# A change to a kernel

A Trainium2 kernel in raw Bass. Each change is traced through the code before it is run; then its result is given, and at the end why.

## The inputs

From the reference program:

~~~python
D_MODEL = 2048
BATCH = 1
SEQ = 512
DEPTH = 1
HG_WIDTH = 1024
HG_HEADS = 8
HG_HEAD_DIM = HG_WIDTH // HG_HEADS
HG_CHUNK = 32
RW_WIDTH = 1024
RW_HEAD_DIM = 64
RW_HEADS = RW_WIDTH // RW_HEAD_DIM
RW_DECAY_LORA = 64
RW_AAA_LORA = 64
RW_MV_LORA = 32
RW_GATE_LORA = 160
RW_SHIFT_WIDTH = 3 * RW_WIDTH + RW_DECAY_LORA + RW_AAA_LORA + RW_GATE_LORA
IN_WIDTH = 4 * HG_WIDTH + RW_SHIFT_WIDTH + 2 * D_MODEL
IN_SPLITS = (HG_WIDTH, 2 * HG_WIDTH, 3 * HG_WIDTH, 4 * HG_WIDTH,
             4 * HG_WIDTH + RW_SHIFT_WIDTH, 4 * HG_WIDTH + RW_SHIFT_WIDTH + D_MODEL)
RW_SPLITS = (RW_WIDTH, 2 * RW_WIDTH, 3 * RW_WIDTH, 3 * RW_WIDTH + RW_DECAY_LORA,
             3 * RW_WIDTH + RW_DECAY_LORA + RW_AAA_LORA)
N_GROUPS = 4
EXPERTS_PER_GROUP = 8
N_EXPERTS = N_GROUPS * EXPERTS_PER_GROUP
TOP_K_IN_GROUP = 2
D_EXPERT = 512
DISPATCH_BLOCK = 128
NORM_EPS = 1e-6
RW_GN_EPS = 64e-5
kernel_name = 'hybrid_hgrn2_rwkv7_hier_moe'
~~~

The reference program's inputs, by name, type and shape:

~~~text
x: float32 [1, 512, 2048]
norm_mix_w: float32 [1, 2048]
w_in: float32 [1, 2048, 11552]
hgrn_lb_raw: float32 [1, 1024]
hgrn_onorm_w: float32 [1, 128]
rw_mu: float32 [1, 3360]
rw_w0: float32 [1, 1024]
rw_w_up: float32 [1, 64, 1024]
rw_a0: float32 [1, 1024]
rw_a_up: float32 [1, 64, 1024]
rw_g_up: float32 [1, 160, 1024]
rw_k_k: float32 [1, 1024]
rw_k_a: float32 [1, 1024]
rw_r_k: float32 [1, 16, 64]
rw_ln_w: float32 [1, 1024]
rw_ln_b: float32 [1, 1024]
rw_v0: float32 [0, 1024]
rw_v_down: float32 [0, 1024, 32]
rw_v_up: float32 [0, 32, 1024]
w_branch_hg: float32 [1, 1024, 2048]
w_branch_rw: float32 [1, 1024, 2048]
w_out: float32 [1, 2048, 2048]
norm_ffn_w: float32 [1, 2048]
router_group_w: float32 [1, 2048, 4]
router_group_b: float32 [1, 4]
router_expert_w: float32 [1, 2048, 32]
router_expert_b: float32 [1, 32]
expert_w_gate: float32 [1, 32, 2048, 512]
expert_w_up: float32 [1, 32, 2048, 512]
expert_w_down: float32 [1, 32, 512, 2048]
final_norm_w: float32 [2048]
~~~

## The kernel

This version passes the check below. Parts that the changes do not touch are left out, as marked.

~~~python
from contextlib import ExitStack
import numpy as np
import concourse.bass as bass
from concourse import mybir
ALU = mybir.AluOpType
ACT = mybir.ActivationFunctionType
F32 = mybir.dt.float32
F32R = mybir.dt.float32r
BF16 = mybir.dt.bfloat16
I32 = mybir.dt.int32
U32 = mybir.dt.uint32
AX_X = mybir.AxisListType.X
P = 128
D = 2048
T = 512
# ... lines 16 to 20 left out
RW_CHUNK = 64
# ... lines 22 to 27 left out
SLOTS = 64
# ... lines 29 to 37 left out
CONST = {n: i for i, n in enumerate(
# ... lines 39 to 66 left out
class Memory:
    def __init__(self, nc, ctx):
        self.nc, self.ctx, self.sems = nc, ctx, []
# ... lines 70 to 74 left out
    def sb(self, name, shape, dt=F32):
        return self.ctx.enter_context(self.nc.sbuf_tensor(name, shape, dt))
# ... lines 77 to 82 left out
    def psum(self, name, shape, dt=F32):
        return self.ctx.enter_context(self.nc.psum_tensor(name, shape, dt))
    def sem(self, *names):
        s = [self.nc.alloc_semaphore(n) for n in names]
        self.sems += s
        return s[0] if len(s) == 1 else s
class Order:
    def __init__(self, eng, sem, base=0):
        self.eng, self.sem, self.base, self.n = eng, sem, base, 0
    def done(self, ins):
        self.n += 1
        ins.then_inc(self.sem, 1)
    def wait(self):
        self.eng.wait_ge(self.sem, self.base + self.n)
def wait_apart(eng, passed, sem, value):
    eng.wait_ge(sem, value)
    eng.sem_inc(passed, 1)
# ... lines 100 to 108 left out
def make_ring(mem, tag, sems, inner=(KT, P), depth=2):
# ... lines 110 to 121 left out
def ring_hi(act, ring, slot, m, turn):
    act.wait_ge(ring["raw_in"][slot], 16 * turn + 16)
    act.wait_ge(ring["unit_done"], m + 1)
    act.activation(ring["hi"][slot][:], ring["raw"][slot][:], ACT.Copy).then_inc(ring["hi_done"], 1)
def ring_lo(dve, ring, slot, m):
    dve.wait_ge(ring["hi_done"], m + 1)
    dve.tensor_tensor(ring["lo"][slot][:], ring["raw"][slot][:], ring["hi"][slot][:].bitcast(F32),
                      ALU.subtract).then_inc(ring["lo_done"], 1)
# ... lines 130 to 135 left out
def phase_norm(nc, io, keep):
    with ExitStack() as ctx:
        mem = Memory(nc, ctx)
        x_sb = mem.sb("x_sb", [P, TT, D])
        sq = mem.sb("x_square", [P, D])
        rows = mem.sb("param_rows", [P, P])
# ... lines 142 to 155 left out
        def _(sp):
# ... lines 157 to 160 left out
            sp.dma_start(keep["const"][:, 0:1, :], io["square_constants"][:, 0:1, :]).then_inc(const_in, 16)
            sp.wait_ge(zeroed, 1)
            mu = io["rw_mu"][0]
# ... lines 164 to 178 left out
        def _(act):
# ... lines 180 to 190 left out
            act.activation(ring["hi"][0][:], ring["raw"][0][:], ACT.Copy).then_inc(ring["hi_done"], 1)
            act.wait_ge(par_done, 1)
            for k in range(KT):
                act.wait_ge(turned, (TT - 1) * min(BANKS, KT) + k + 1 if k < BANKS else TT * k + TT)
                w = keep["par"][:, ROWS["norm_mix"][0] + k:ROWS["norm_mix"][0] + k + 1]
                act.activation(keep["xn_hi"][:, k, :], tr[k % BANKS][:], ACT.Copy, scale=w).then_inc(hi_done, 1)
            act.wait_ge(ring["raw_in"][1], 16)
            act.activation(ring["hi"][1][:], ring["raw"][1][:], ACT.Copy).then_inc(ring["hi_done"], 1)
        @block.vector
        def _(dve):
# ... lines 201 to 224 left out
            for k in range(KT):
                dve.wait_ge(hi_done, k + 1)
                w = keep["par"][:, ROWS["norm_mix"][0] + k:ROWS["norm_mix"][0] + k + 1]
                dve.scalar_tensor_tensor(keep["xn_lo"][:, k, :], tr[k % BANKS][:], w, keep["xn_hi"][:, k, :].bitcast(F32),
                                         ALU.mult, ALU.subtract).then_inc(lo_done, 1)
# ... lines 230 to 232 left out
        def _(pool):
            pool.wait_ge(ring["hi_done"], 1)
            pool.tensor_tensor(ring["lo"][0][:], ring["raw"][0][:], ring["hi"][0][:].bitcast(F32),
                               ALU.subtract).then_inc(ring["lo_done"], 1)
        @block.tensor
        def _(pe):
            ident = keep["const"][:, CONST["ident"], :]
            pe.wait_ge(const_in, 16)
            def turn(t, k):
                pe.transpose(tr[k % BANKS][:, t * P:(t + 1) * P], x_sb[:, t, k * P:(k + 1) * P], ident).then_inc(turned, 1)
# ... lines 243 to 247 left out
            pe.transpose(par_ps[:], rows[:], ident).then_inc(par_turned, 1)
# ... lines 249 to 266 left out
def store_split(pool, io, y, row, split, count, stored):
    pool.tensor_copy(y[:, 1, :], y[:, 0, :].bitcast(F32)).then_inc(split, 1)
    wait_apart(pool, io["pool_waits"], split, count + 1)
    pool.tensor_tensor(y[:, 0, :], y[:, 0, :].bitcast(F32), y[:, 1, :].bitcast(F32), ALU.subtract).then_inc(split, 1)
# ... lines 271 to 291 left out
def phase_hgrn(nc, io, keep, block, sems):
# ... lines 293 to 297 left out
    with ExitStack() as ctx:
        mem = Memory(nc, ctx)
# ... lines 300 to 302 left out
        tmp_f, tmp_q, f_sb, k_sb, logf, cum, dm, dl, q_sb = (
# ... lines 304 to 316 left out
        eps = mem.sb("hg_eps", [P, 1])
# ... lines 318 to 323 left out
        o_done, sq_ready, mean_done, rs_ready, y_ready, y_stored = sems.sem(
# ... lines 325 to 346 left out
        def _(pool):
# ... lines 348 to 351 left out
            pool.sem_inc(gate_free, 2)
            pool.sem_inc(y_free, 1)
            def head(i, last):
                for g in range(0 if last else HG_GATES):
# ... lines 356 to 359 left out
                    pool.sem_inc(gate_free, 1)
# ... lines 361 to 363 left out
                pool.sem_inc(y_free, 1)
# ... lines 365 to 368 left out
        def _(act):
            act.sem_inc(z_read[0], 1)
            act.wait_ge(const_ready, 2)
            def head(i, last):
# ... lines 373 to 379 left out
                for u in range(4 if last else UNITS):
# ... lines 381 to 384 left out
                    elif u == 1:
                        sigmoid(u, tmp_q[:]).then_inc(q_sigmoid, 1)
                        act.wait_ge(f_ready, i + 1)
                        act.activation(logf[:], f_sb[:], ACT.Ln).then_inc(logf_ready, 1)
# ... lines 389 to 399 left out
                    elif u == 2:
                        ring_used(act, ring, m + u)
                        act.activation(v_t[:], z[0][:], ACT.Copy).then_inc(z_read[0], 1)
                    elif u == 3:
                        act.wait_ge(turned, 2 * i + 1)
                        act.activation(v_tok[:], tr[0][:].rearrange("p (a b) -> p a b", b=P),
                                       ACT.Copy).then_inc(v_tok_ready, 1)
# ... lines 407 to 414 left out
                act.wait_ge(mean_done, i + 1)
                order.done(act.activation(rs[:], mn_ps[:], ACT.Ln, bias=eps[:], scale=1.0 / P))
                order.wait()
                act.activation(rs[:], rs[:], ACT.Exp, scale=-0.5).then_inc(rs_ready, 1)
# ... lines 419 to 421 left out
            def square(i):
                act.wait_ge(o_done, i + 1)
                act.activation(o_sq[:], o_ps[:], ACT.Square).then_inc(sq_ready, 1)
# ... lines 425 to 428 left out
        def _(dve):
            dve.sem_inc(ring["lo_done"], 2)
            dve.sem_inc(z_read[1], 1)
# ... lines 432 to 435 left out
            def head(i, last):
# ... lines 437 to 453 left out
                dve.tensor_tensor(chunks(dl, P), c[:, :, P - 1:P].to_broadcast([P, TT, P]), c,
                                  ALU.subtract).then_inc(decays_ready, 1)
# ... lines 456 to 494 left out
        def _(pe):
            pe.sem_inc(ring["unit_done"], 2)
            ident = keep["const"][:, CONST["ident"], :]
            def head(i, last):
                m = UNITS * i
                units = 4 if last else UNITS
                def dense(u, n):
                    if n == 0:
                        ring_ready(pe, ring, m + u)
                        pe.wait_ge(z_read[u % 2], UNITS // 2 * i + u // 2 + 1)
                    mm = dense_pass(pe, z[u % 2][:], ring, u % 2, keep["xn_hi"], keep["xn_lo"], n)
                    if n == PASSES * KT - 1:
                        mm.then_inc(ring["unit_done"], 1)
                at = [3 * PASSES * KT]
                def fill(upto):
                    for n in range(at[0], upto):
                        dense(n // (PASSES * KT), n % (PASSES * KT))
                    at[0] = upto
                for u in range(1, 3):
                    for n in range(PASSES * KT):
                        dense(u, n)
# ... lines 516 to 518 left out
                for t in range(TT):
                    mm = pe.transpose(tr[0][:, tile(t)], v_t[:, tile(t)], ident)
                mm.then_inc(turned, 1)
                pe.wait_ge(qk_ready, i + 1)
                for t in range(TT):
                    mm = pe.transpose(tr[1][:, tile(t)], k_last[:, tile(t)], ident)
# ... lines 525 to 554 left out
                pe.matmul(mn_ps[:], keep["const"][:, CONST["ones"], :], o_sq[:], start=True, stop=True).then_inc(mean_done, 1)
                if not last:
                    for n in range(PASSES * KT):
                        dense(UNITS, n)
# ... lines 559 to 561 left out
def rwkv_early(mem, sems):
    early = {
        "zc": [mem.sb(f"rw_zc{u}", [P, T + 1]) for u in range(3)],
        "low": [mem.sb(f"rw_low{u}", [P, T]) for u in range(3)],
        "cum": mem.sb("rw_cum", [P, T]),
        "reset": mem.sb("rw_reset", [P, T], BF16), "eps": mem.sb("rw_eps", [P, 1]),
# ... lines 568 to 572 left out
def phase_rwkv(nc, io, keep, block, sems, early):
    PAIRS = HEADS
    N_CHUNKS = T // RW_CHUNK
    LEVELS = (2, 4, 8, 16, 32)
    HALF = P // 2
# ... lines 578 to 583 left out
    DECAY = float(np.exp(-0.5))
    DVE_STEPS = 26
    ACT_STEPS = 2
    w_in = k_tiles(io["w_in"][0])
    with ExitStack() as ctx:
        mem = Memory(nc, ctx)
        ring, z, z_read = keep["ring"], keep["z"], keep["z_read"]
        twin = [mem.psum(f"rw_b{b}", [P, 2, T]) for b in range(3)]
        zc, low, cum, reset, eps, const_ready, w_wa, w_g1, w_g2 = (early[n] for n in (
            "zc", "low", "cum", "reset", "eps", "const_ready", "w_wa", "w_g1", "w_g2"))
        r, k, v, g, e_a, kk, sq, lw, cum_x, dl, e_cum, e_neg, kh, ba = (
            mem.sb("rw_" + n, [P, T]) for n in (
                "r", "k", "v", "g", "e_a", "kk", "sq", "lw", "cum_x", "dl", "e_cum", "e_neg", "kh", "ba"))
        bonus = k
        y_out = mem.sb("rw_y_out", [P, 2, T], F32R)
        gates, g_rs = (e_neg, e_cum, cum_x, dl), ba
        QUADS = N_CHUNKS // 2
        kb, kbd = (mem.sb("rw_" + n, [P, QUADS, 4, RW_CHUNK]) for n in ("kb", "kbd"))
        ar = mem.sb("rw_ar", [P, N_CHUNKS, 2, RW_CHUNK])
        vu = mem.sb("rw_vu", [P, N_CHUNKS, P])
        gs = mem.sb("rw_gs", [P, 2, N_CHUNKS, 3, RW_CHUNK])
        FOR_A, FOR_R, KB_TOK = range(3)
# ... lines 606 to 617 stand in the diff
        head_major = lambda b: b[:, :, 0:QUADS * RW_CHUNK].rearrange("p h (q t) -> p h q t", t=RW_CHUNK)
        chunked = lambda a: a[:].rearrange("p (c t) -> p c t", t=RW_CHUNK)
        of_chunk = lambda a: a[:].rearrange("p (q i) k -> p i q k", i=2)
        products_of = lambda b, j: b[:].rearrange("p i (q j t) -> p i q j t", j=2, t=RW_CHUNK)[:, :, :, j, :]
        dve_o, act_o, low_copied, low_ready = sems.sem("rw_dve_o", "rw_act_o", "low_copied", "low_ready")
        lora_in, lora_done, mixed = sems.sem("lora_in", "lora_done", "rw_mixed")
# ... lines 624 to 627 left out
            "tok_done", "tok_by_act", "tok_by_dve", "mats_done", "mats_ready")
        xm_ready, xtr_done, x_ready, t_done, t_ready, xmul_done = sems.sem(
            "xm_ready", "xtr_done", "x_ready", "t_done", "t_ready", "xmul_done")
        akv_done, e_done, carry_done, tail_by_act, tail_by_dve, s_done, s_ready = sems.sem(
# ... lines 632 to 639 stand in the diff
        BEFORE = BASE + FIRST + UNITS * (PAIRS - 1) + LAST_UNITS
        keep.update(ring_before=BEFORE, rw_gate_stored=gate_stored, rw_gates=16 * (HG_GATES * (PAIRS - 1) + LAST_UNITS),
                    rw_last_y=last_y, rw_y_stored=y_stored)
        def gate_rows(p, last):
# ... lines 644 to 646 left out
        def _(sp):
            for u in range(3):
                ring_load(sp, ring, u % 2, BASE + u, w_in[:, :, (LORA_COL, LORA_COL + P, LORA_COL + 288 - P)[u]:][:, :, 0:P])
            def lora(p, col):
                wait_apart(sp, ring["passed"], lora_done, 3 * p + 3)
                up = lambda w: w[:, bass.ds(col, P)]
                sp.dma_start(w_wa[0:HALF, :], up(io["rw_w_up"][0])).then_inc(lora_in, 16)
                sp.dma_start(w_wa[HALF:P, :], up(io["rw_a_up"][0])).then_inc(lora_in, 16)
                sp.dma_start(w_g1[:], up(io["rw_g_up"][0][0:P, :])).then_inc(lora_in, 16)
                sp.dma_start(w_g2[96:P, :], up(io["rw_g_up"][0][P:, :])).then_inc(lora_in, 16)
            def pair_units(p, q, last):
                cols = [] if last else [RW_COL + WIDTH * u + P * (p + 1) for u in range(3)]
                cols += [GATE_COL + P * row for row in gate_rows(p, last)]
                for u, col in enumerate(cols):
# ... lines 661 to 671 left out
        def _(pool):
            pool.sem_inc(y_free, 1)
            pool.sem_inc(gate_free, 1)
            def store(p, q, half, last):
# ... lines 676 to 689 left out
                pool.sem_inc(y_free, 1)
                pool.wait_ge(gate_stored, 16 * HG_GATES * (p + 1))
                pool.sem_inc(gate_free, 1)
# ... lines 693 to 698 left out
        def _(act):
            act.sem_inc(y_rs, 1)
            act.wait_ge(const_ready, 2)
            def copy_out(m, u, slot):
                ring_used(act, ring, BASE + m)
                act.activation(zc[u][:, 1:T + 1], z[slot][:], ACT.Copy).then_inc(z_read[slot], 1)
# ... lines 705 to 712 left out
            act.activation(low[0][0:HALF, :], low[0][0:HALF, :], ACT.Tanh).then_inc(low_ready, 1)
            act.wait_ge(low_copied, 3)
            for u in (1, 2):
                act.activation(low[u][:], low[u][:], ACT.Sigmoid).then_inc(low_ready, 1)
# ... lines 717 to 723 left out
            act.wait_ge(carry_zeroed, 1)
            def pair(p, q, half, last):
# ... lines 726 to 739 left out
                act.wait_ge(mixed, p + 4)
                act.activation(lw[:], twin[0][:, 0, :], ACT.Sigmoid, bias=cols[:, W0, :]).then_inc(w_a_ready, 1)
                act.wait_ge(kk_ready, p + 1)
                act.activation(sq[:], kk[:], ACT.Square).then_inc(kk_sq, 1)
                act.wait_ge(lora_done, 3 * p + 5)
                act.activation(e_a[:], twin[0][:, 1, :], ACT.Sigmoid, bias=cols[:, A0, :]).then_inc(w_a_ready, 1)
                act.wait_ge(lora_done, 3 * p + 6)
                act.activation(g[:], twin[1][:, 0, :], ACT.Copy).then_inc(g_ready, 1)
                act.wait_ge(kk_max, p + 1)
                order.done(act.activation(sq[:], sq[:], ACT.Ln))
                order.wait()
                act.activation(sq[:], sq[:], ACT.Exp, scale=-0.5).then_inc(kk_rs, 1)
                act.wait_ge(decays_ready, p + 1)
                act.wait_ge(gate_free, p + 1)
                act.activation(e_neg[:], cum[:], ACT.Exp, scale=DECAY)
                act.activation(e_cum[:], cum[:], ACT.Exp, scale=-DECAY)
                act.activation(g_last[:], chunked(cum)[:, :, RW_CHUNK - 1], ACT.Exp, scale=-DECAY)
                act.activation(cum_x[:], cum_x[:], ACT.Exp, scale=-DECAY)
                act.activation(dl[:], dl[:], ACT.Exp, scale=-DECAY).then_inc(exps_ready, 1)
                act.wait_ge(tok_done, 3 * p + 1)
                for i, rows in enumerate(halves):
                    act.activation(vu[rows, i:N_CHUNKS:2, :], twin[2][rows, 0, :].rearrange("p (q f) -> p q f", f=P),
                                   ACT.Copy).then_inc(tok_by_act, 1)
                act.wait_ge(tok_done, 3 * p + 2)
                act.activation(a_tok[:], twin[2][:, 1, :].rearrange("p (q f) -> p q f", f=P), ACT.Copy).then_inc(tok_by_act, 1)
# ... lines 765 to 768 left out
                for lv in range(len(LEVELS)):
                    act.wait_ge(xtr_done, 5 * p + lv + 1)
                    act.activation(x_tr[:], twin[0][:, 0, :].rearrange("p (q s) -> p q s", s=P), ACT.Copy).then_inc(x_ready, 1)
# ... lines 772 to 782 left out
                act.activation(vu[halves[1], 0:N_CHUNKS:2, :], twin[0][halves[1], 0, :].rearrange("p (q f) -> p q f", f=P),
                               ACT.Copy).then_inc(tail_by_act, 1)
                for h in range(2):
                    act.wait_ge(e_done, 2 * p + h + 1)
                    act.activation(gs[halves[0], h, 1:N_CHUNKS:2, FOR_R:, :],
                                   twin[1][halves[0], h, :].rearrange("p (q j t) -> p q j t", j=2, t=RW_CHUNK),
                                   ACT.Copy).then_inc(tail_by_act, 1)
                act.wait_ge(carry_done, p + 1)
                act.activation(of_chunk(carry)[halves[0], :, :, 0:HALF], products_of(twin[0], 1)[halves[0]], ACT.Copy
                               ).then_inc(tail_by_act, 1)
                if not last:
                    split(5)
                read_out(3)
                if last:
# ... lines 797 to 805 stand in the diff
                act.activation(g_rs[:], g_rs[:], ACT.Exp, scale=-0.5).then_inc(y_rs, 1)
                if not last:
                    read_out(4)
                assert order.n == ACT_STEPS
            with act.Fori(0, PAIRS // 2 - 1) as j:
                for q in range(2):
# ... lines 812 to 815 left out
        def _(dve):
            const = lambda n, half: keep["const"][:, CONST[n], RW_CHUNK * half:RW_CHUNK * half + RW_CHUNK]
            eight = lambda a, n: a.rearrange("p (a t) -> p a t", a=1).to_broadcast([P, 8, n])
            mask = eight(keep["const"][:, CONST["mask64"], :], P)
            ident64, step1 = (const("ident_step1", n) for n in range(2))
            steps = [const(*c) for c in (("step2_step4", 0), ("step2_step4", 1), ("step8_step16", 0), ("step8_step16", 1),
                                         ("step32", 0))]
            pairs_of = lambda a: a.rearrange("p (a b t) -> p a b t", a=1, b=1).to_broadcast([P, 2, QUADS, RW_CHUNK])
            dve.wait_ge(const_ready, 2)
            order0 = Order(dve, low_copied)
# ... lines 826 to 834 stand in the diff
            ring_lo(dve, ring, 0, BASE + 2)
            low_mix(1, 1, TURN + 2)
            ring_lo(dve, ring, 1, BASE + 3)
            low_mix(2, 0, TURN + 3)
# ... lines 839 to 841 left out
            def pair(p, q, half, last):
# ... lines 843 to 854 left out
                for src, dst, tmp, n in ((zc[0], r, cum, 0), (zc[1], k, lw, 1), (zc[2], v, dl, 2)):
                    order.done(tt(tmp[:], src[:, 0:T], src[:, 1:T + 1], ALU.subtract))
                order.wait()
                for src, dst, tmp, n in ((zc[0], r, cum, 0), (zc[1], k, lw, 1), (zc[2], v, dl, 2)):
# ... lines 859 to 861 left out
                ins.then_inc(mixed, 1)
# ... lines 863 to 865 left out
                order.done(dve.tensor_tensor_scan(cum[:], reset[:], lw[:], 0.0, ALU.mult, ALU.add))
                order.wait()
                order.done(tt(cum_x[:], cum[:], lw[:], ALU.subtract))
                cum_c = chunked(cum)
                tt(chunked(dl), cum_c[:, :, RW_CHUNK - 1:RW_CHUNK].to_broadcast([P, N_CHUNKS, RW_CHUNK]), cum_c,
                   ALU.subtract).then_inc(decays_ready, 1)
                dve.wait_ge(kk_sum, p + 1)
                dve.tensor_scalar(sq[:], twin[1][:, 1, :], 1e-12, None, ALU.max).then_inc(kk_max, 1)
# ... lines 874 to 878 left out
                order.done(dve.scalar_tensor_tensor(bonus[:], r[:], cols[:, R_K, :], kh[:], ALU.mult, ALU.mult))
                dve.wait_ge(kk_rs, p + 1)
                order.done(tt(kk[:], kk[:], sq[:], ALU.mult))
# ... lines 882 to 886 left out
                for i in range(2):
                    order.done(dve.scalar_tensor_tensor(at_turned[:, :, 1 - i, :], quads(kk)[:, :, i, :], -1.0,
# ... lines 889 to 897 left out
                dve.tensor_copy(gs[:, :, :, KB_TOK, :].rearrange("p h c k -> p c h k"),
                                twin[0][:].rearrange("p b (c h k) -> p (b c) h k", h=2, k=HALF)).then_inc(tok_by_dve, 1)
# ... lines 900 to 908 left out
                tt(every, every, eight(ident64, RW_CHUNK), ALU.add).then_inc(xm_ready, 1)
# ... lines 910 to 917 left out
                dve.tensor_copy(vu[halves[0], 1:N_CHUNKS:2, :], twin[0][halves[0], 1, :].rearrange("p (q f) -> p q f", f=P)
                                ).then_inc(tail_by_dve, 1)
                split(4)
                for h in range(2):
                    dve.wait_ge(e_done, 2 * p + h + 1)
                    dve.tensor_copy(gs[halves[1], h, 0:N_CHUNKS:2, FOR_R:, :],
                                    twin[2][halves[1], h, :].rearrange("p (q j t) -> p q j t", j=2, t=RW_CHUNK)
                                    ).then_inc(tail_by_dve, 1)
                dve.wait_ge(carry_done, p + 1)
                dve.tensor_copy(of_chunk(carry)[halves[1], :, :, HALF:P], products_of(twin[0], 1)[halves[1]]).then_inc(tail_by_dve, 1)
                r_at = ar[:].rearrange("p (q i) j t -> p i q j t", i=2)[:, :, :, 1, :]
                for h in (1, 0):
                    if h == 0:
                        dve.wait_ge(tail_by_act, ACT_TAIL * p + 4)
                    tt(r_at[halves[h]], r_at[halves[h]], products_of(twin[0], 0)[halves[h]], ALU.add).then_inc(tail_by_dve, 1)
                dve.wait_ge(s_done, (N_CHUNKS - 1) * p + 1)
                dve.tensor_copy(state[:, 1, :], twin[1][:, 1, 0:HALF]).then_inc(s_ready, 1)
                for c in range(1, N_CHUNKS - 1):
                    dve.wait_ge(s_done, (N_CHUNKS - 1) * p + c + 1)
                    dve.wait_ge(s_ready, (N_CHUNKS - 1) * p + c)
                    dve.scalar_tensor_tensor(state[:, c + 1, :], state[:, c, :], g_last[:, c:c + 1],
# ... lines 939 to 949 stand in the diff
                order.done(tt(y_mid[:], y_mid[:], bonus[:], ALU.add))
                order.wait()
                dve.wait_ge(y_free, p + 1)
                tt(y_out[:, 0, :].bitcast(F32), y_mid[:], g[:], ALU.mult).then_inc(y_ready, 1)
                if last:
                    y_f, y_hi = y_out[:, 0, :].bitcast(F32), keep["y_hi"][:, KT - 1, :]
                    ring_used(dve, ring, BEFORE - 1)
                    dve.wait_ge(y_ready, PAIRS)
                    dve.tensor_copy(y_hi, y_f).then_inc(last_hi, 1)
                    dve.wait_ge(last_hi, 1)
                    tt(keep["y_lo"][:, KT - 1, :], y_f, y_hi.bitcast(F32), ALU.subtract).then_inc(last_y, 1)
# ... lines 961 to 966 stand in the diff
            dve.wait_ge(z_read[1], TURN + 4)
            with dve.Fori(0, PAIRS // 2 - 1) as j:
                for q in range(2):
                    pair(2 * j + q, q, j, False)
# ... lines 971 to 973 left out
        def _(pe):
            ident = keep["const"][:, CONST["ident"], :]
            block64 = keep["const"][:, CONST["block64"], :]
            pe.sem_inc(lora_done, 3)
            def whole_unit(m, slot, count):
                ring_ready(pe, ring, BASE + m)
                pe.wait_ge(z_read[slot], TURN + count)
                for n in range(PASSES * KT):
                    mm = dense_pass(pe, z[slot][:], ring, slot, keep["xn_hi"], keep["xn_lo"], n)
                mm.then_inc(ring["unit_done"], 1)
# ... lines 984 to 989 stand in the diff
                at_n = [0]
                def hg_half(count):
                    for n in range(at_n[0] - total, min(at_n[0] - total + count, 2 * HG_HALF)):
                        merge_half(pe, keep, n // HG_HALF, n % HG_HALF)
                        at_n[0] += 1
                def dense(count):
                    own = min(count, max(total - at_n[0], 0))
                    if last:
                        hg_after = count - own
                    for _ in range(own):
                        u, n = at_n[0] // (PASSES * KT), at_n[0] % (PASSES * KT)
                        slot = (q + u) % 2
                        if n == 0:
                            ring_ready(pe, ring, unit0 + u)
                            pe.wait_ge(z_read[slot], TURN + UNITS * half + (FIRST + UNITS * q + u) // 2 + 1)
                        mm = dense_pass(pe, z[slot][:], ring, slot, keep["xn_hi"], keep["xn_lo"], n)
                        if n == PASSES * KT - 1:
                            mm.then_inc(ring["unit_done"], 1)
                        if last and u == LAST_UNITS - 1 and n == HG_HALF - 1:
                            mm.then_inc(keep["xn_half_used"], 1)
                        at_n[0] += 1
                    if last and hg_after:
# ... lines 1012 to 1017 stand in the diff
                pe.matmul(twin[1][:, 0, :], w_g1[:], low[1][:], start=True, stop=False)
                pe.matmul(twin[1][:, 0, :], w_g2[:], low[2][:], start=False, stop=True).then_inc(lora_done, 1)
# ... lines 1020 to 1030 stand in the diff
                mm.then_inc(tok_done, 1)
                chunk_rows = lambda a, c: a[:, c // 2, 2 * (c % 2):2 * (c % 2) + 2, :]
                for c in range(N_CHUNKS):
                    mm = pe.transpose(twin[0][:, c // 4, P * (c % 4):P * (c % 4) + P], chunk_rows(kbd, c), ident)
                mm.then_inc(tok_done, 1)
                dense(8)
                pe.wait_ge(g_ready, p + 1)
                pe.wait_ge(tok_by_dve, p + 1)
                for c in range(N_CHUNKS):
                    for h, rows in enumerate(halves):
# ... lines 1041 to 1045 left out
                quad = lambda c: slice(RW_CHUNK * (c // 2), RW_CHUNK * (c // 2) + RW_CHUNK)
                for c in range(N_CHUNKS):
                    for h, rows in enumerate(halves):
                        mm = pe.matmul(twin[2][halves[1 - c % 2], h, quad(c)], ar[rows, c, 0, :], kb[rows, c // 2, 1 + c % 2, :],
                                       start=True, stop=True, skip_group_check=True)
                mm.then_inc(mats_done, 1)
                dense(18)
                at_level = (6,) * len(LEVELS)
                for lv in range(len(LEVELS)):
                    pe.wait_ge(xm_ready, 6 * p + lv + 1)
                    for q4 in range(QUADS):
                        mm = pe.transpose(twin[0][:, 0, P * q4:P * q4 + P], x_mat[:, q4, :, :], ident)
                    mm.then_inc(xtr_done, 1)
                    wait_apart(pe, keep["pe_waits"], mats_ready, 2 * p + 2)
                    for c in range(N_CHUNKS):
                        q4, m = c // 2, 1 - c % 2
                        for h, rows in enumerate(halves):
                            mm = pe.matmul(twin[1][rows, m, quad(c)], gs[halves[m], h, c, FOR_A, :], x_mat[halves[m], q4, h, :],
                                           start=True, stop=True, skip_group_check=True)
                    mm.then_inc(t_done, 1)
                    dense(at_level[lv])
                    wait_apart(pe, keep["pe_waits"], t_ready, 5 * p + lv + 1)
                    wait_apart(pe, keep["pe_waits"], x_ready, 5 * p + lv + 1)
                    for c in range(N_CHUNKS):
                        q4, m = c // 2, 1 - c % 2
                        for h, rows in enumerate(halves):
                            mm = pe.matmul(twin[2][halves[m], h, quad(c)], x_tr[rows, q4, RW_CHUNK * m:RW_CHUNK * m + RW_CHUNK],
                                           tm[rows, m, q4, :], start=True, stop=True, skip_group_check=True)
                    mm.then_inc(xmul_done, 1)
                    dense(at_level[lv] if lv < len(LEVELS) - 1 else 0)
                head = lambda h: slice(HALF * h, HALF * h + HALF)
                of_q = lambda c, h: slice(P * (c // 2) + HALF * h, P * (c // 2) + HALF * h + HALF)
                for c in range(N_CHUNKS):
                    i, rows = c % 2, halves[c % 2]
                    for h in range(2):
                        mm = pe.matmul(twin[0][halves[1 - i], i, of_q(c, h)], gs[rows, h, c, FOR_A, :], vu[rows, c, head(h)],
                                       start=True, stop=True, skip_group_check=True)
                mm.then_inc(akv_done, 1)
                dense(4)
                wait_apart(pe, keep["pe_waits"], xm_ready, 6 * p + 6)
                for h in range(2):
                    for c in range(N_CHUNKS):
                        q4, m = c // 2, 1 - c % 2
                        mm = pe.matmul(twin[1 + m][halves[m], h, P * q4:P * q4 + P], x_mat[halves[m], q4, h, :],
                                       gs[halves[m], h, c, FOR_R:, :], start=True, stop=True, skip_group_check=True)
                    mm.then_inc(e_done, 1)
                dense(6)
                wait_apart(pe, keep["pe_waits"], tail_by_act, ACT_TAIL * p + 3)
                wait_apart(pe, keep["pe_waits"], tail_by_dve, DVE_TAIL * p + 3)
                for c in range(N_CHUNKS):
                    q4, m = c // 2, 1 - c % 2
                    for h, rows in enumerate(halves):
                        mm = pe.matmul(twin[0][rows, c % 2, P * q4:P * q4 + P], a_tok[halves[m], q4, head(h)],
                                       gs[halves[m], h, c, FOR_R:, :], start=True, stop=True, skip_group_check=True)
                mm.then_inc(carry_done, 1)
                for c in range(N_CHUNKS - 1):
                    for h, rows in enumerate(halves):
                        mm = pe.matmul(twin[1][rows, 1, HALF * c:HALF * c + HALF], gs[:, h, c, KB_TOK, :], vu[:, c, head(h)],
                                       start=(c == 0), stop=(c == 0), skip_group_check=True)
                mm.then_inc(s_done, 1)
                for c in range(N_CHUNKS):
                    for h, rows in enumerate(halves):
                        pe.matmul(twin[2][rows, h, RW_CHUNK * c:RW_CHUNK * c + RW_CHUNK], vu[:, c, head(h)], gs[:, h, c, FOR_R, :],
                                  start=(c == 0), stop=(c == 0), skip_group_check=True)
                dense(2)
                wait_apart(pe, keep["pe_waits"], tail_by_act, ACT_TAIL * p + 4)
                wait_apart(pe, keep["pe_waits"], tail_by_dve, DVE_TAIL * p + 4)
                for c in range(1, N_CHUNKS - 1):
                    pe.wait_ge(s_ready, (N_CHUNKS - 1) * p + c)
                    pe.matmul(twin[1][:, 1, HALF * c:HALF * c + HALF], carry[:, c, :], state[:, c, :], start=False, stop=True,
                              skip_group_check=True).then_inc(s_done, 1)
                    dense(3)
                wait_apart(pe, keep["pe_waits"], tail_by_dve, DVE_TAIL * p + 6)
                wait_apart(pe, keep["pe_waits"], s_ready, (N_CHUNKS - 1) * (p + 1))
                for c in range(1, N_CHUNKS):
                    for h, rows in enumerate(halves):
                        mm = pe.matmul(twin[2][rows, h, RW_CHUNK * c:RW_CHUNK * c + RW_CHUNK], state[rows, c, :], ar[rows, c, 1, :],
                                       start=False, stop=True, skip_group_check=True)
# ... lines 1124 to 1133 stand in the diff
                for q in range(2):
                    pair(2 * j + q, q, j, False)
            for q in range(2):
                pair(PAIRS - 2 + q, q, PAIRS // 2 - 1, q == 1)
def merge_slot(f):
    return (f + 1) % 2
def merge_hi(act, keep, f):
# ... lines 1141 to 1144 left out
    act.activation(ring["hi"][slot][:], ring["raw"][slot][:], ACT.Copy).then_inc(ring["hi_done"], 1)
# ... lines 1146 to 1154 left out
def phase_merge(nc, io, keep, block, sems):
# ... lines 1156 to 1160 left out
    with ExitStack() as ctx:
        mem = Memory(nc, ctx)
# ... lines 1163 to 1165 left out
        part_h, part_r, merged = keep["low"]
        out_a, out_b, z_rw = (mem.psum(n, [P, 2, T]) for n in ("mg_out_a", "mg_out_b", "mg_z_rw"))
# ... lines 1168 to 1175 left out
        keep.update(branch_parts=parts, h_squares_done=squares, h_ready=h_ready)
# ... lines 1177 to 1235 left out
        def _(act):
            def hi(f, slot, turn):
                act.wait_ge(ring["raw_in"][slot], 16 * ((BEFORE + 1 - slot) // 2) + 32 * turn + 32)
                act.wait_ge(ring["unit_done"], BEFORE + f + 1)
                act.activation(ring["hi"][slot][:], ring["raw"][slot][:], ACT.Copy).then_inc(ring["hi_done"], 1)
            with act.Fori(0, half) as j:
                for q in range(2):
# ... lines 1243 to 1245 left out
                    act.activation(one(m_hi, f), merged[:], ACT.Copy).then_inc(sum_hi, 1)
            act.sem_inc(squares, 1)
# ... lines 1248 to 1257 left out
        def _(dve):
            dve.wait_ge(keep["rw_gate_stored"], keep["rw_gates"])
            with dve.Fori(0, half) as j:
                for q in range(2):
# ... lines 1262 to 1270 left out
                    dve.tensor_tensor(one(m_lo, f), merged[:], one(m_hi, f).bitcast(F32), ALU.subtract).then_inc(sum_lo, 1)
            dve.wait_ge(parts, KT)
            dve.sem_inc(branches_done, 1)
# ... lines 1274 to 1285 left out
        def _(pe):
# ... lines 1287 to 1303 left out
            for j in range(N_OUT):
                out = banks[j % 2]
                for kq in range(4):
# ... lines 1307 to 1325 left out
                    else:
                        pe.wait_ge(group_done, 4 * j + 4)
                        pe.sem_inc(ring["unit_done"], 1)
# ... lines 1329 to 1337 left out
def route_loads(sp, io, keep):
    pre, router_in = keep["pre"], keep["router_in"]
    sp.wait_ge(keep["branch_parts"], KT)
    for part, key in ((slice(0, N_GROUPS), "router_group"), (slice(N_GROUPS, N_GROUPS + N_EXPERTS), "router_expert")):
        sp.dma_start(pre["w_router"][:, :, part], k_tiles(io[key + "_w"][0])).then_inc(router_in, 16)
        n = part.stop - part.start
        sp.dma_start(pre["bias"][:, part], io[key + "_b"].to_broadcast([P, n])).then_inc(router_in, 16)
    sp.dma_start(pre["places"], io["square_constants"][:, len(CONST), :]).then_inc(router_in, 16)
    sp.dma_start(pre["w_perm"][:].rearrange("p (n j) -> p n j", j=4),
                 io["norm_ffn_w"].rearrange("a (n p j) -> p (a n) j", p=P, j=4)).then_inc(router_in, 16)
def route_consts(dve, keep):
    pre, made = keep["pre"], Order(dve, keep["const_made"], keep["params_made"])
    ramp, ident = keep["const"][:, CONST["ramp"], :], keep["const"][:, CONST["ident"], :]
# ... lines 1351 to 1383 left out
        def sb(self, name, shape, dt=F32):
            self.words += -(-int(np.prod(shape[1:])) // 32) * 32
            return np.empty(shape, np.uint8)
# ... lines 1387 to 1406 left out
    both = mem.sb("ex_x", [P, D])
# ... lines 1408 to 1413 left out
def phase_route(nc, io, keep, block, mem, sems):
    NL = N_GROUPS + N_EXPERTS
# ... lines 1416 to 1418 left out
    bank = keep["banks"]
    pre = keep["pre"]
    w_r, bias, fold, lg_t, ones_e, limits, ramp_late, from_middle, evens, value, empty, ceiling, slots, expert_slot = (pre[n] for n in (
# ... lines 1422 to 1435 left out
    keep.update(rs_slot=rs_slot, rs_table=rs_table, wt_table=wt_table, tok_f=tok_f)
# ... lines 1437 to 1440 left out
        keep[key] = [[keep[key][0], mem.sb(f"ex_{key}0b", [P, 4, D_EXPERT])], [keep[key][1], second(n)]] + [[w, w] for w in keep[key][2:]]
# ... lines 1442 to 1472 left out
    low, high = slice(0, NL), slice(P // 2, P // 2 + NL)
# ... lines 1474 to 1478 left out
    after = lambda eng, name: eng.wait_ge(dve_o, at[name])
# ... lines 1480 to 1500 left out
        order = Order(dve, dve_o)
        tt, ts, stt = dve.tensor_tensor, dve.tensor_scalar, dve.scalar_tensor_tensor
# ... lines 1503 to 1606 left out
        order = keep["route_order"]
        tt, ts, stt = dve.tensor_tensor, dve.tensor_scalar, dve.scalar_tensor_tensor
# ... lines 1609 to 1654 left out
        order = keep["route_order"]
# ... lines 1656 to 1666 left out
    def _(act):
        def copy(k):
# ... lines 1669 to 1671 left out
            act.activation(h_t[k % 4], turn_ps[k % 4], ACT.Copy).then_inc(h_t_ready, 1)
# ... lines 1673 to 1679 left out
        act.activation(lg_t[low, :], lgt_ps[low, :], ACT.Copy).then_inc(lgt_read, 1)
# ... lines 1681 to 1686 left out
    def _(pe):
        ident, ones = keep["const"][:, CONST["ident"], :], keep["const"][:, CONST["ones"], :]
# ... lines 1689 to 1731 left out
    def tables(pe):
        ident = keep["const"][:, CONST["ident"], :]
# ... lines 1734 to 1738 left out
        pe.matmul(expert_ps, of_expert[:], ident, start=True, stop=True, skip_group_check=True).then_inc(pe_done, 1)
# ... lines 1740 to 1745 left out
def phase_experts(nc, io, keep, block, mem, sems):
# ... lines 1747 to 1758 left out
    h, xg, w_perm, bank = keep["h"], keep["xg"], keep["pre"]["w_perm"], keep["banks"]
# ... lines 1760 to 1771 left out
    low, high = slice(0, SLOTS), slice(SLOTS, P)
    halves = (low, high)
# ... lines 1774 to 1791 left out
    def _(dve):
        def copy_one(s, turned):
            for g in range(2):
                dve.wait_ge(x_turned, turned + g + 1)
                scale = w_perm[:, 8 * g:8 * g + 8].rearrange("p (k a) -> p k a", a=1).to_broadcast([P, 8, SLOTS])
                dve.tensor_tensor(x_t[:, 8 * g:8 * g + 8, halves[s]], x_one[g], scale, ALU.mult).then_inc(x_ready, 1)
        def copy_two(turned):
            for g in range(4):
                dve.wait_ge(x_turned, turned + g + 1)
                scale = w_perm[:, 4 * g:4 * g + 4].rearrange("p (k a) -> p k a", a=1).to_broadcast([P, 4, P])
                dve.tensor_tensor(x_t[:, 4 * g:4 * g + 4, :], x_two[g], scale, ALU.mult).then_inc(x_ready, 1)
# ... lines 1803 to 1817 left out
        def pair(i, first):
# ... lines 1819 to 1835 left out
            for c in range(2):
                dve.wait_ge(y_hi_done, i + c + 1)
                dve.tensor_tensor(by_c(y_lo, c), by_c(y, c), by_c(y_hi, c).bitcast(F32), ALU.subtract).then_inc(y_lo_done, 1)
# ... lines 1839 to 1844 left out
        order = Order(dve, dve_o)
# ... lines 1846 to 1937 left out
    def _(act):
        keep["route_exps"](act)
        n_blocks = blocks(act)
        def one(b, i, u, first):
            act.wait_ge(product_done, b + 1)
            act.activation(sig[low, :], gate_up[low, :], ACT.Sigmoid, scale=rs[u][low, :]).then_inc(sig_ready, 1)
            act.wait_ge(h_turned, b + 1)
            act.activation(h_t, h_ps, ACT.Copy).then_inc(h_ready, 1)
# ... lines 1946 to 1948 left out
            for c in range(2):
                act.wait_ge(down_done, 2 * b + c + 1)
                for k, part in enumerate(halves):
                    f = HALF_D * k + D_EXPERT * c
                    act.activation(y[halves[u], f:f + D_EXPERT], down_ps[c][part, :], ACT.Copy,
                                   scale=w_slot[part, :]).then_inc(y_read, 1)
                if u == 1:
                    act.wait_ge(y_read, 4 * b + 2 * c + 6)
                    act.activation(by_c(y_hi, c), by_c(y, c), ACT.Copy).then_inc(y_hi_done, 1)
# ... lines 1958 to 1964 left out
        for c in range(2):
            for t in range(TT):
# ... lines 1967 to 1971 left out
                act.activation(two(junk), two(h[:, t, :]), ACT.Square, accum_out=parts[:, c, t:t + 1]).then_inc(squared, 1)
# ... lines 1973 to 1977 left out
    def _(pe):
# ... lines 1979 to 1981 left out
        pe.sem_inc(unit_used, 2 * UNITS)
        pe.sem_inc(y_read, 4)
        pe.sem_inc(spread_done, SPREAD)
        pe.sem_inc(added, SPREAD)
        pe.sem_inc(y_lo_done, 1)
# ... lines 1987 to 2104 left out
def phase_trunk(nc, io, keep, trunk):
    with ExitStack() as ctx:
        mem, tiles = Memory(nc, ctx), Memory(nc, trunk)
# ... lines 2108 to 2119 left out
        def _(pool):
# ... lines 2121 to 2127 left out
            pool.memset(reset[:].rearrange("p (c t) -> p c t", t=RW_CHUNK)[:, :, 0:1], 0.0).then_inc(ready, 1)
# ... lines 2129 to 2140 left out
        mem = Memory(nc, ctx)
        keep = {
            "par": mem.sb("par", [P, P]), "one_ka": mem.sb("one_minus_k_a", [P, HEADS]),
            "lb": mem.sb("lb", [P, 4, HEADS]), "weights": mem.sb("weights", [P, 2, TT]),
            "pool_waits": mem.sem("pool_waits_passed"), "pe_waits": mem.sem("pe_waits_passed"),
        }
# ... lines 2147 to 2183 left out
~~~

## The check

Each version is built for the chip and then run in the instruction-level simulator with its race detector on. The run must end, and the outputs must be finite and agree with the reference within bounds. A version can fail by a data race, a semaphore race, a deadlock, NaN or inf, wrong values, a read of memory that it has not written, or a refusal by the build. The simulator fills memory that was never written with NaN and refuses most reads of bytes that still belong to an earlier tile.

## Change 1, to the kernel above

~~~diff
--- before.py
+++ after.py
@@ -606,12 +606,13 @@
         a_tok = mem.sb("rw_a_tok", [P, QUADS, P])
         tm = mem.sb("rw_tm", [P, 2, QUADS, RW_CHUNK])
         carry = mem.sb("rw_carry", [P, N_CHUNKS, P])
+        center = mem.sb("rw_center", [P, P])
         x_mat = mem.sb("rw_x_mat", [P, QUADS, 2, RW_CHUNK])
         x_tr = mem.sb("rw_x_tr", [P, QUADS, P])
         state = tm[:].rearrange("p i q t -> p (i q) t")
         g_last = mem.sb("rw_g_last", [P, N_CHUNKS])
         cols, one_ka, mus = mem.sb("rw_cols", [P, 7, 1]), mem.sb("rw_one_ka", [P, 1, 1]), mem.sb("rw_mus", [P, 3, 1])
-        y_sb, y_mid, at_turned = cum, lw, lw[:].rearrange("p (q i t) -> p q i t", i=2, t=RW_CHUNK)
+        mixed_z, y_mid, at_turned = cum, lw, lw[:].rearrange("p (q i t) -> p q i t", i=2, t=RW_CHUNK)
         halves = (slice(0, HALF), slice(HALF, P))
         W0, A0, K_K, K_A, R_K, LN_W, LN_B = range(7)
         quads = lambda a: a[:].rearrange("p (q i t) -> p q i t", i=2, t=RW_CHUNK)
@@ -632,8 +633,8 @@
             "akv_done", "e_done", "carry_done", "tail_by_act", "tail_by_dve", "s_done", "rw_s_ready")
         ACT_TAIL, DVE_TAIL = 4, 6
         carry_zeroed = sems.sem("carry_zeroed")
-        y_done, y_copied, mean_done, y_centered, y_sq, var_done, y_rs, bonus_sum = sems.sem(
-            "rw_y_done", "y_copied", "rw_mean_done", "y_centered", "y_sq", "rw_var_done", "y_rs", "bonus_sum")
+        y_done, y_sq, var_done, y_rs, bonus_sum, bonus_read = sems.sem(
+            "rw_y_done", "y_sq", "rw_var_done", "y_rs", "bonus_sum", "bonus_read")
         y_ready, y_stored, y_free, y_split = sems.sem("rw_y_ready", "rw_y_stored", "rw_y_free", "rw_y_split")
         last_hi, last_y = sems.sem("rw_last_y_hi", "rw_last_y")
         gate_stored, gate_free = sems.sem("rw_gate_stored", "rw_gate_free")
@@ -797,9 +798,7 @@
                     merge_hi(act, keep, 1)
                 act.wait_ge(y_done, p + 1)
                 for h, rows in enumerate(halves):
-                    act.activation(y_sb[rows, :], twin[2][rows, h, :], ACT.Copy).then_inc(y_copied, 1)
-                act.wait_ge(y_centered, p + 1)
-                act.activation(sq[:], y_mid[:], ACT.Square).then_inc(y_sq, 1)
+                    act.activation(sq[rows, :], twin[2][rows, h, :], ACT.Square).then_inc(y_sq, 1)
                 act.wait_ge(var_done, p + 1)
                 order.done(act.activation(g_rs[:], twin[0][:, 1, :], ACT.Ln, bias=eps[:], scale=1.0 / HALF))
                 order.wait()
@@ -826,9 +825,9 @@
             mu = keep["par"][:, ROWS["mu_wa"][0]:ROWS["mu_wa"][0] + 3]
             def low_mix(u, slot, count):
                 dve.wait_ge(z_read[slot], count)
-                dve.tensor_tensor(y_sb[:], zc[u][:, 0:T], zc[u][:, 1:T + 1], ALU.subtract).then_inc(mixed, 1)
+                dve.tensor_tensor(mixed_z[:], zc[u][:, 0:T], zc[u][:, 1:T + 1], ALU.subtract).then_inc(mixed, 1)
                 dve.wait_ge(mixed, u + 1)
-                order0.done(dve.scalar_tensor_tensor(low[u][:], y_sb[:], mu[:, u:u + 1], zc[u][:, 1:T + 1], ALU.mult, ALU.add))
+                order0.done(dve.scalar_tensor_tensor(low[u][:], mixed_z[:], mu[:, u:u + 1], zc[u][:, 1:T + 1], ALU.mult, ALU.add))
                 order0.wait()
             ring_lo(dve, ring, 1, BASE + 1)
             low_mix(0, 0, TURN + 2)
@@ -939,11 +938,11 @@
                                              twin[1][:, 1, HALF * c:HALF * c + HALF], ALU.mult, ALU.add).then_inc(s_ready, 1)
                 split(5)
                 dve.wait_ge(bonus_sum, p + 1)
-                order.done(tt(bonus[:], twin[1][:, 0, :], v[:], ALU.mult))
-                dve.wait_ge(mean_done, p + 1)
-                dve.scalar_tensor_tensor(y_mid[:], twin[0][:, 0, :], -1.0 / HALF, y_sb[:], ALU.mult, ALU.add).then_inc(y_centered, 1)
+                tt(bonus[:], twin[1][:, 0, :], v[:], ALU.mult).then_inc(bonus_read, 1)
+                dve.wait_ge(bonus_read, p + 2)
                 dve.wait_ge(y_rs, p + 2)
-                order.done(tt(y_mid[:], y_mid[:], g_rs[:], ALU.mult))
+                for h, rows in enumerate(halves):
+                    order.done(tt(y_mid[rows, :], twin[2][rows, h, :], g_rs[rows, :], ALU.mult))
                 order.wait()
                 order.done(dve.tensor_scalar(y_mid[:], y_mid[:], cols[:, LN_W, :], cols[:, LN_B, :], ALU.mult, ALU.add))
                 order.wait()
@@ -961,6 +960,9 @@
                 assert order.n == DVE_STEPS, order.n
             dve.wait_ge(keep["hg_gate_free"], HG_GATES * HEADS)
             dve.wait_ge(keep["hg_y_free"], HEADS + 1)
+            dve.scalar_tensor_tensor(center[:], keep["const"][:, CONST["block64"], :], -1.0 / HALF,
+                                     keep["const"][:, CONST["ident"], :], ALU.mult, ALU.add)
+            dve.sem_inc(bonus_read, 1)
             dve.memset(carry[:], 0.0).then_inc(carry_zeroed, 1)
             dve.wait_ge(carry_zeroed, 1)
             dve.wait_ge(z_read[0], TURN + 4)
@@ -984,6 +986,7 @@
             for m in range(FIRST):
                 whole_unit(m, m % 2, m // 2 + 1)
             pe.wait_ge(keep["hg_y_ready"], HEADS)
+            pe.wait_ge(carry_zeroed, 1)
             def pair(p, q, half, last):
                 unit0 = BASE + FIRST + UNITS * p
                 total = PASSES * KT * (LAST_UNITS if last else UNITS)
@@ -1012,6 +1015,7 @@
                         hg_half(hg_after)
                 pe.wait_ge(lora_in, 64 * p + 64)
                 pe.wait_ge(low_ready, 3)
+                pe.wait_ge(bonus_read, p + 1)
                 pe.wait_ge(y_rs, p + 1)
                 pe.matmul(twin[0][:, 0, :], w_wa[0:HALF, :], low[0][0:HALF, :], start=True, stop=True).then_inc(lora_done, 1)
                 pe.matmul(twin[0][:, 1, :], w_wa[HALF:P, :], low[0][HALF:P, :], start=True, stop=True).then_inc(lora_done, 1)
@@ -1020,11 +1024,12 @@
                 dense(42)
                 pe.wait_ge(kk_sq, p + 1)
                 pe.matmul(twin[1][:, 1, :], block64, sq[:], start=True, stop=True).then_inc(kk_sum, 1)
-                dense(45)
+                dense(47)
                 pe.wait_ge(operands_ready, 2 * p + 2)
                 pe.wait_ge(w_a_ready, 2 * p + 2)
                 for q4 in range(QUADS):
-                    mm = pe.transpose(twin[2][:, 0, P * q4:P * q4 + P], v[:, P * q4:P * q4 + P], ident)
+                    mm = pe.matmul(twin[2][:, 0, P * q4:P * q4 + P], v[:, P * q4:P * q4 + P], center[:], start=True, stop=True,
+                                   skip_group_check=True)
                 mm.then_inc(tok_done, 1)
                 for q4 in range(QUADS):
                     mm = pe.transpose(twin[2][:, 1, P * q4:P * q4 + P], lw[:, P * q4:P * q4 + P], ident)
@@ -1124,10 +1129,7 @@
                 mm.then_inc(y_done, 1)
                 pe.matmul(twin[1][:, 0, :], block64, bonus[:], start=True, stop=True).then_inc(bonus_sum, 1)
                 dense(12)
-                pe.wait_ge(y_copied, 2 * p + 2)
-                pe.matmul(twin[0][:, 0, :], block64, y_sb[:], start=True, stop=True).then_inc(mean_done, 1)
-                dense(12)
-                pe.wait_ge(y_sq, p + 1)
+                pe.wait_ge(y_sq, 2 * p + 2)
                 pe.matmul(twin[0][:, 1, :], block64, sq[:], start=True, stop=True).then_inc(var_done, 1)
                 dense(total)
             with pe.Fori(0, PAIRS // 2 - 1) as j:
~~~

### Trace

1. Hunks in order.
 - New SBUF tile `center` [128,128] fp32, 512 bytes per partition. `y_sb` becomes `mixed_z`, still an alias of `cum`.
 - Semaphores `y_copied`, `mean_done`, `y_centered` go; `bonus_read` comes.
 - ACT: the two copies out of `twin[2]` become two Squares into `sq`, each incrementing `y_sq`; the wait on `y_centered` goes.
 - DVE prologue: rename in `low_mix`.
 - DVE tail: `bonus` increments `bonus_read`; the centring op goes; the scale reads `twin[2]` by halves.
 - DVE setup: builds `center`, then `sem_inc(bonus_read, 1)`.
 - PE: wait on `carry_zeroed`; wait on `bonus_read`; `dense(45)` to `dense(47)`; v transposes become matmuls by `center`; mean matmul and one `dense(12)` go; `y_sq` target is now 2p+2.

2. Does centring v centre y? `center` = ident − block64/64. `pe.matmul(out, v[:, tokens], center[:])` gives v.T @ center, token-major v with each 64-channel head mean removed. Every later y term is linear in `vu`: `akv` uses `vu` and its result is copied back into `vu`, the state matmul has `vu` as moving operand, and y uses `vu` or `state`. The removed op subtracted block64·y/64, which confirms block64 as ones. The `bonus` uses `v[:]`, uncentred, as before. The algebra holds, and `scale=1.0 / HALF` turns the sum of squares into the variance.

3. Is `center` ready? DVE writes it, then `memset(carry).then_inc(carry_zeroed, 1)`. The Trainium skill (PSUM) states that the VectorE queue is strict FIFO and that an attached increment fires on completion, so `carry_zeroed` = 1 follows both writes. PE waits for it before pair 0. Its inputs in `const` were loaded in `phase_norm`, before this block. Its bytes follow the waits on `hg_gate_free` and `hg_y_free`, the same gate that lets `carry` overlay old tiles.

4. Does the PE wait on `carry_zeroed` close a cycle? DVE reaches the memset after its low mixes and the two hg counts. The low mixes need units from `whole_unit`, all issued before the new wait. The hg counts come from the pool, from stores of the earlier phase. The DVE waits for z_read TURN + 4 follow the memset. No printed dependency needs pair 0 on PE.

5. `bonus_read` by hand. Setup gives 1. At p=0, PE needs 1, DVE's bonus product makes 2, DVE waits p+2 = 2. At p=1, PE needs 2, DVE makes 3. At p=7, PE needs 8 and DVE makes 9. The early sequencer increment does not publish `center`; it only opens the first use. The new PE wait matters: `twin[1][:, 0, :]` is rewritten by the g matmul in the next pair, and `y_rs` no longer implies that DVE read the bonus sum.

6. Steps counter. Removed: one `order.done` on bonus. The y scale goes from one to two. Net 0, so `DVE_STEPS = 26` and its assertion stand. The bonus read-after-write at `tt(y_mid, y_mid, bonus)` is closed by DVE's own wait on `bonus_read`; the two halves by `order.wait()`.

7. `y_sq`: two increments per pair, 2 at p=0, 16 at p=7; PE waits 2p+2. Each Square reads rows of half h from bank h of `twin[2]`, after `y_done`. `sq` was already written at this place, well after the kk reads.

8. `twin[2]` now lives longer. DVE reads it after `y_rs` p+2, which follows both Squares through `y_sq`, `var_done`, Ln and Exp, so ACT and DVE do not share a bank at once. The next PE write there is the v matmul of the next pair, after `operands_ready` 2p+4, an increment that DVE makes after its `order.wait()` on these reads. `twin[0]` bank 1, read by Ln, is kept by PE's wait for `y_rs`. One PSUM input and one SBUF input at equal start partitions are legal.

9. Removed waits. PE loses `y_copied`; its role passes to `y_sq`. DVE loses `mean_done`; nothing else used `twin[0]` bank 0 there. The next lora matmuls write both `twin[0]` banks after `y_rs`. The var matmul follows PE's `tail_by_dve` wait for 6p+6 and `tail_by_act` wait for 4p+4, so the carry products have been read.

10. Dense counts. Old cumulative: 42, 87, 95, then 113 after the 18; new: 42, 89, 97, 115. With 48 steps per unit (three passes over KT=16), unit 2 starts at n=96. It now starts inside `dense(8)`, before the `g_ready` and `tok_by_dve` waits and before `mats_done`. It needs hi/lo splits and a read of unit 0's z. Unit 0 finished at n=47, so these can be ready; the exact ACT and DVE places (lines 765 to 768, 889 to 897, 900 to 908) are left out. A deadlock would need that split or read behind `mats_done`.

11. Unit 3, n=144: the old totals at level 2 are 119, 131, 143 for the first denses of levels 0, 1, 2; the new ones are 121, 133, 145. The start moves before the `t_ready` and `x_ready` waits of level 2. `xtr_done` and `t_done` of that level are already given, so only a split, or the read of unit 1's z, placed behind `xmul_done` of level 2 would block. Those lines are left out too.

12. Unit 4, n=192: old 194 at c=5, new 193 at c=4 in the state loop. DVE's `split(4)` sits before `e_done`, far earlier. After the y matmuls the count is 211 instead of 221; `dense(total)` flushes the rest. ACT's `read_out(3)` needs n=191, reached in the state loop before `y_done`. That order survives.

13. Build rules: fp32 matmul, K=128, M=128, N=128, each output inside one bank, is legal. Each `start=True` clears bits, not data, so earlier quads keep their values. Space grows by 512 bytes; the total cannot be formed, since `const`, the ring and other keep tiles are in left-out lines. The visible tiles are large, so this stays a residual risk of H.

14. Weighing: data paths, counts and PSUM reuse all close on printed lines. The riskiest new access is DVE's late read of `twin[2]`, closed by `pe.wait_ge(operands_ready, 2 * p + 2)` before the next v matmul. The remaining doubt is the earlier start of units 2 and 3 against unseen split places (D), then space (H). The forecast is a pass.

Verdict before the run: it passes the check (chance of passing: 77 in 100).

### Result

The version failed with a data race.

~~~text
PsumBankConflict: PSUM bank conflict (core 0): PE WRITE(mg_z_rw) and the earlier DVE READ(rw_b2) both use PSUM bank 6, partitions 0-31, and nothing orders them: the earlier instruction is DVE instruction #822 and engine PE is only synchronized with DVE instructions through #820.
Prior Instruction I-3083 : DVE TensorTensor wait:S[y_rs]>=9 out=[dt.float32@rw_lw_set:[[512, 64], [1, 512]]] in=[dt.float32@rw_b2_set:[[1024, 64], [1, 512]], dt.float32@rw_ba_set:[[512, 64], [1, 512]]] op=AluOpType.mult  update:S[rw_dve_o]++1
Current Instruction I-6640 :  PE Matmult wait:S[mg_y_in1]>=32 out=[dt.float32@mg_z_rw_set:[[1024, 128], [1, 512]]] in=[dt.float32r@y_hi_set+4096:[[8192, 128], [1, 512]], dt.float32r@in_hi1_set+1024:[[2048, 128], [1, 128]]] start_tensor_calc=True stop_tensor_calc=False tile_size=(128, 128) tile_position=(0, 0) 
~~~

## Trying a fix

The message says that PE's write to `mg_z_rw` in bank 6 is not ordered after DVE #822, the read of `rw_b2`, that is `twin[2]`, in the first half of the new y scale; PE is synchronized with DVE only through #820. Its wait `y_rs` >= 9 is p + 2 at p = 7, the last pair. Between pairs, `operands_ready` orders this read before the next v matmul. After pair 7 no such matmul comes, and PE goes on to the merge. The changed line reading `twin[2]` in `order.done(tt(y_mid[rows, :], ...))` set this off: formerly ACT's copies were its last readers and PE waited for `y_copied`. PE must wait for both halves. `y_ready` reaches `PAIRS` after them; one wait after the last pair also covers the bonus product and Ln reads.

~~~diff
--- before.py
+++ after.py
@@ -1138,4 +1138,5 @@
             for q in range(2):
                 pair(PAIRS - 2 + q, q, PAIRS // 2 - 1, q == 1)
+            pe.wait_ge(y_ready, PAIRS)
 def merge_slot(f):
     return (f + 1) % 2
~~~

DVE increments `y_ready` once per pair, after `order.wait()` on both scaled halves, so the value 8 puts every read of `twin[2]` before PE's first write in `phase_merge`. The wait follows the var matmul and `dense(total)`, so DVE has all that it needs from PE; `y_free` comes from pair 6's store. No count or space changes. The remaining risk is a second conflict or an unseen value bound that the race hid. A pass is likely. Chance of passing: 87 in 100.

The patched version passed the check.

The run confirms that the patched version passes the check; it was not run on a chip. The patch cures the fault and keeps the whole change. `y_ready` comes three DVE operations after the last `twin[2]` read, so it also orders those three before PE's work in `phase_merge`. The merge work that `hg_half` issues inside pair 7 comes before the wait; the body of `merge_half` is left out, so its banks cannot be read here. An increment on the second half's scale would be closer. That `y_free` needs only pair 6's store rests partly on left-out pool lines.

## Why change 1 failed

The deciding rule is that two engines may not touch one PSUM bank and quadrant with nothing ordering them. It is the message's, and the Trainium skill's PSUM page agrees: two engines there at once raise `PSUM_COLLISION`. Before the change, PE's wait on `y_copied` in every pair, the last included, put the last read of `twin[2]` before all that PE did next. A chip is exposed too, and an early PE write would also destroy y. Not run there.

The trace in hindsight. Step 8 went wrong. It said "The next PE write there is the v matmul of the next pair, after `operands_ready` 2p+4", and step 14 rested the pass on that line. It holds for p=0 to 6. At p=7 there is no next pair, though `pair(PAIRS - 2 + q, q, PAIRS // 2 - 1, q == 1)` marks the last one. Step 8's remark on `twin[0]` bank 1 and step 9's on the lora matmuls lean on the same missing pair; in the patched version the wait on `y_ready` covers the Ln read there as well. Step 5 has the same gap: it checks the bonus read of `twin[1][:, 0, :]` only against the next pair. PE's last wait on `bonus_read` is for 8, while the read at p=7 gives 9, so nothing printed in change 1 orders that read before the merge either.

`phase_merge` prints `out_a, out_b, z_rw` as three PSUM tensors of the same [P, 2, T] size as the three `twin` tensors, a printed sign that banks are reused. `y_rs` cannot cover the final read for PE at any value printed: ACT gives the ninth increment before that read, and DVE waits for it. Step 9 listed `y_copied` as removed and passed its role to `y_sq`. That covers ACT's Squares only, not the DVE read that now ends the tensor's life.

The dense counts in steps 10 to 12 recount correctly from the printed calls; lines 1041 to 1045 are left out.

To carry over. When a change moves the last read of a PSUM tensor to another engine or behind a later wait, follow the final trip into the next phase and find what orders that read before the phase's first PE write to the same banks.
